# A change to a kernel

A Trainium2 kernel in Tile for eight cores. Each change is traced through the code before it is run; then its result is given, and at the end why.

## The inputs

From the reference program:

~~~python
D_MODEL = 1024
BATCH = 1
SEQ = 256
DEPTH = 1
MEM_LEN = 256
DA_HEADS = 4
DA_QK_DIM = 64
DA_V_DIM = 2 * DA_QK_DIM
DA_QK_WIDTH = DA_HEADS * 2 * DA_QK_DIM
DA_WIDTH = DA_HEADS * DA_V_DIM
Q_BLOCK = 128
HG_HEADS = 4
HG_K = 128
HG_V = 128
HG_WIDTH = HG_HEADS * HG_K
HG_CHUNK = 64
CA_HEADS = 4
CA_DIM = 128
CA_WIDTH = CA_HEADS * CA_DIM
N_BRANCH = 3
IN_WIDTHS = (DA_QK_WIDTH, DA_QK_WIDTH, DA_WIDTH,
             HG_WIDTH, HG_WIDTH, HG_HEADS * HG_V, HG_HEADS * HG_V,
             CA_WIDTH, N_BRANCH * D_MODEL)
IN_TOTAL = sum(IN_WIDTHS)
N_EXPERTS = 16
N_GROUPS = 4
EXPERTS_PER_GROUP = N_EXPERTS // N_GROUPS
TOP_K = 2
D_EXPERT = 512
EPS = 1e-6
kernel_name = "hybrid_diffattn_hgrn2_memxattn_groupmoe"
_drawn_inputs = setup_float32
def setup_float32(seed: int = 0) -> dict:
    key = jax.random.key(0)
    ks = jax.random.split(key, 20)
    f32 = jnp.float32
    D = D_MODEL
    n = lambda k, shape, s: jax.random.normal(k, shape, f32) * s
    return {
        "x": n(ks[0], (BATCH, SEQ, D), 1.0),
        "mem": n(ks[1], (BATCH, MEM_LEN, D), 1.0),
        "g_mix": 1.0 + n(ks[2], (DEPTH, D), 0.02),
        "w_in": n(ks[3], (DEPTH, D, IN_TOTAL), D ** -0.5),
        "da_lambda": n(ks[4], (DEPTH, 4, DA_QK_DIM), 0.1),
        "da_sub_g": 1.0 + n(ks[5], (DEPTH, DA_V_DIM), 0.02),
        "hg_lower_bounds": n(ks[6], (DEPTH, HG_WIDTH), 0.1),
        "hg_out_g": 1.0 + n(ks[7], (DEPTH, HG_V), 0.02),
        "g_mem": 1.0 + n(ks[8], (DEPTH, D), 0.02),
        "w_mem_kv": n(ks[9], (DEPTH, D, 2 * CA_WIDTH), D ** -0.5),
        "w_branch": n(ks[10], (DEPTH, N_BRANCH, DA_WIDTH, D), DA_WIDTH ** -0.5),
        "w_out": n(ks[11], (DEPTH, D, D), 0.5 * D ** -0.5),
        "g_ffn": 1.0 + n(ks[12], (DEPTH, D), 0.02),
        "w_router": n(ks[13], (D, N_EXPERTS), D ** -0.5),
        "router_bias": n(ks[14], (N_EXPERTS,), 0.01),
        "w_exp_gate": n(ks[15], (DEPTH, N_EXPERTS, D, D_EXPERT), D ** -0.5),
        "w_exp_up": n(ks[16], (DEPTH, N_EXPERTS, D, D_EXPERT), D ** -0.5),
        "w_exp_down": n(ks[17], (DEPTH, N_EXPERTS, D_EXPERT, D), 0.5 * D_EXPERT ** -0.5),
        "g_final": 1.0 + n(ks[18], (D,), 0.02),
    }
def setup_float32(seed=0):
    import zlib
    import numpy as np
    out = dict(_drawn_inputs(seed))
    spreads = {}
    factors = {'da_lambda': 58.724,
     'hg_out_g': 20.341,
     'g_mem': 8.0,
     'g_final': 8.447,
     'da_sub_g': 5.471,
     'g_ffn': 3.359}
    for name, (base, spread) in spreads.items():
        noise = np.random.default_rng([zlib.crc32(name.encode()), seed]).standard_normal(out[name].shape)
        drawn = base * np.exp(spread * noise) if base else spread * noise
        out[name] = __import__('jax').numpy.asarray(drawn.astype(out[name].dtype))
    for name, factor in factors.items():
        out[name] = (out[name] * factor).astype(out[name].dtype)
    return out
def setup_inputs():
    return {k: jnp.asarray(v).astype(jnp.bfloat16) for k, v in setup_float32(0).items()}
~~~

## The kernel

This version passes the check below. Parts that the changes do not touch are left out, as marked.

~~~python
import numpy as np
import ml_dtypes
from contextlib import ExitStack
from concourse import mybir
import concourse.bass as bass
from concourse.masks import make_identity
BF = mybir.dt.bfloat16
F32 = mybir.dt.float32
U32 = mybir.dt.uint32
ALU = mybir.AluOpType
ACT = mybir.ActivationFunctionType
AX = mybir.AxisListType
GROUPS = [list(range(8))]
EPS = 1e-6
NEG = -1e30
BIG = 1e30
ALL = ("core_a", "core_b", "hbm")
CAP = 64
OFF = 1024
def input_shard_spec():
    return {
        "w_branch": (None, None, None, ALL),
        "w_exp_gate": (None, ALL, None, None),
        "w_exp_up": (None, ALL, None, None),
        "w_exp_down": (None, ALL, None, None),
    }
SHARE = {"xsrc": "shl8", "w_d0": "hhl8", "w_d1": "shl8", "zs": "xt", "dS": "st", "hs": "st", "gt": "hho8", "ysel": "hE", "xs0": "hK", "h2T": "hkk", "aT": "hlf", "x3": "hvv", "PT": "hD", "mgH": "q0"}
# ... lines 28 to 60 left out
def kernel(tc, ins, outs):
# ... lines 62 to 64 left out
    NS = shared_np.shape[1]
# ... lines 66 to 69 left out
    pid = nc.partition_id()
    head = pid // 2
    role = pid % 2
    with ExitStack() as ctx:
        cp = ctx.enter_context(tc.sbuf_pool(name="const", bufs=1))
# ... lines 75 to 77 left out
        pm = ctx.enter_context(tc.psum_pool(name="pm", bufs=3))
        pa = ctx.enter_context(tc.psum_pool(name="pa", bufs=3))
        def sb(shape, dt, name):
            return ap.tile(shape, dt, name=name, tag=SHARE.get(name, name))
# ... lines 82 to 86 left out
        xt = sb([128, 2, 1024], BF, "xt")
        ld(out=xt[:, 0], in_=x[0:128, :])
        grow = cp.tile([8, 3, 128], BF, name="grow")
        gcol = cp.tile([128, 3, 8], BF, name="gcol")
        g8 = gcol[:, 2]
        nc.scalar.dma_start(out=grow[:, 0], in_=ins["g_mix"][0].rearrange("(k p) -> k p", p=128))
        ld(out=xt[:, 1], in_=x[128:256, :])
        cs = cp.tile([128, NS], F32, name="cs")
        def wload(dst, src, off):
            return ld(out=dst, in_=src[:, :, bass.ds(off, 128)])
        def wtile(src, off, name):
            t = wp.tile([128, 8, 128], BF, name=name)
            if src is not None:
                wload(t[:], src, off)
            return t
# ... lines 102 to 107 left out
        BR = (1, 0, 2)
# ... lines 109 to 113 left out
        for arm in tc.Switch({mybir.EngineType.SP: role}, 2):
            ld(out=st[:], in_=(mem if arm else x).rearrange("(t p) d -> p t d", p=128))
            ld(out=grow[:, 1], in_=ins["g_mem" if arm else "g_mix"][0].rearrange("(k p) -> k p", p=128))
            wload(w_gt[0][:], w_in, 4096 + BR[0] * 1024 + pid * 128)
            wload(w_k[:], w_kv if arm else w_in, (0 if arm else 512) + head * 128)
            wload(w_v[:], w_kv if arm else w_in, (512 if arm else 1024) + head * 128)
        pc = cp.tile([128, 6], F32, name="pc")
        ld(out=pc[:], in_=percore_d[bass.ds(pid, 1)].rearrange("o p f -> p (o f)"))
        bias = cp.tile([128, 2, 256], BF, name="bias")
        ld(out=cs[:, 128:256], in_=shared_d[:, 128:256])
        ld(out=bias[:], in_=bias_d[bass.ds(pid, 1)].rearrange("o p j f -> p (o j) f"))
        masks = cp.tile([128, 512], BF, name="masks")
        ld(out=masks[:], in_=masks_d[:, :])
        lamt = cp.tile([128, 4, 64], BF, name="lamt")
        ld(out=lamt[:], in_=ins["da_lambda"][0:1].to_broadcast([128, 4, 64]))
        gd = cp.tile([128, 2], BF, name="gd")
        ld(out=gd[:, 0:1], in_=ins["da_sub_g"][0].rearrange("(p o) -> p o", o=1))
        ld(out=gd[:, 1:2], in_=ins["hg_out_g"][0].rearrange("(p o) -> p o", o=1))
        w_gt += [wtile(w_in, 4096 + BR[b] * 1024 + pid * 128, f"w_gt{b}") for b in (1, 2)]
        w_br = wp.tile([128, 12, 128], BF, name="w_br")
        ld(out=w_br[:], in_=ins["w_branch"][0].rearrange("b (h p) n -> p (b h) n", p=128))
        w_o = wp.tile([128, 8, 1024], BF, name="w_o")
        ld(out=cs[:, 256:], in_=shared_d[:, 256:])
        ld(out=grow[:, 2], in_=ins["g_ffn"][0].rearrange("(k p) -> k p", p=128))
        g4 = cp.tile([4, 256], BF, name="g4")
        ld(out=g4[:], in_=ins["g_final"][:].rearrange("(q f) -> q f", q=4))
        w_rt = wp.tile([128, 8, 16], BF, name="w_rt")
        ld(out=w_rt[:], in_=ins["w_router"].rearrange("(k p) e -> p k e", p=128))
        rb = cp.tile([32, 16], BF, name="rb")
        ld(out=rb[:], in_=ins["router_bias"][:].unsqueeze(0).to_broadcast([32, 16]))
        w_g = wp.tile([128, 2, 8, 512], BF, name="w_g")
        w_u = wp.tile([128, 2, 8, 512], BF, name="w_u")
        w_d = []
        chunks = []
        def after(i, j):
            tc.add_manual_dep(i.ins, j.ins.name, mybir.DependencyInfo(mybir.DependencyClass.Sync, mybir.DependencyReason.DATA), reason="pace")
        def sources():
            v = ins["w_out"][0].rearrange("(k p) n -> p k n", p=128)
            for q in range(4):
                yield w_o[:, q * 2:q * 2 + 2], v[:, q * 2:q * 2 + 2]
            for e in range(2):
                for wt, nm in ((w_g, "w_exp_gate"), (w_u, "w_exp_up")):
# ... lines 156 to 165 left out
        wsrc = sources()
        def load_next(n, dep=None):
            for _ in range(n):
                i = ld(**dict(zip(("out", "in_"), next(wsrc))))
                if dep is not None:
                    after(i, dep)
                chunks.append(i)
        load_next(7)
        o = 0
        def take(n):
            nonlocal o
            o += n
            return cs[:, o - n:o]
        ident = take(128)
# ... lines 180 to 184 left out
        halfc = pc[:, 0:1]
        yall = [sb([128, 8, 2, 128], BF, n) for n in ("yallH", "yallA0", "yallA1")]
        mrcv = sb([128, 8, 64], BF, "mrcv")
        hall = sb([128, 2, 2, 4, 128], BF, "hall")
        call = sb([128, 2, 16], F32, "call")
        zr = sb([128, 8, 256], BF, "zr")
        oall = [sb([128, 4, 256], BF, f"oall{t}") for t in range(2)]
        shared = [t[:] for t in yall] + [mrcv[:], hall[:], call[:], zr[:]] + [t[:] for t in oall]
        cc = ctx.enter_context(tc.collective(replica_groups=GROUPS, shared_outs=shared, sems=14))
        sems = list(cc.sems)
        def bcast8(dst, src, **pat):
            rs = sems.pop(0)
            inc = cc.remote_dma_broadcast_einops(dst, src, remote_sem=rs, **pat)
            return lambda: cc.wait_inc(rs, inc, acquire=[dst])
        ctx.enter_context(tc.manual_schedule(engines={mybir.EngineType.PE, mybir.EngineType.DVE, mybir.EngineType.Activation, mybir.EngineType.Pool}))
        V, G, A, T = nc.vector, nc.gpsimd, nc.scalar, nc.tensor
        wz = cp.tile([128, 512], BF, name="wz")
        V.memset(wz[:], 0.0)
        identb = cp.tile([128, 128], BF, name="identb")
        make_identity(nc, identb[:])
        mhalf = cp.tile([128, 1], F32, name="mhalf")
        G.memset(mhalf[:], -0.5)
        ones_ = cp.tile([128, 128], F32, name="ones")
        G.memset(ones_[:], 1.0)
        ones = ones_[:]
        AT = sb([128, 6, 128], F32, "hAT")
        G.memset(AT[:, 4], 0.0)
        def warm(n):
            psw = pt.tile([128, 512], F32, name="psw", tag="pt")
            for i in range(n):
                T.matmul(psw[:], lhsT=wz[:, 0:128], rhs=wz[:], start=True, stop=True)
        def rsq_ts(dst, ss, n, mul=1.0):
            V.tensor_scalar(out=dst, in0=ss, scalar1=mul / n, scalar2=mul * EPS, op0=ALU.mult, op1=ALU.add)
        def rsq_pow(dst):
            G.tensor_tensor(out=dst, in0=dst, in1=mhalf[0:dst.shape[0]].to_broadcast(list(dst.shape)), op=ALU.pow)
        def gscale(out_, in_, s):
            G.tensor_scalar(out=out_, in0=in_, scalar1=s, scalar2=0.0, op0=ALU.mult, op1=ALU.add)
        def square(src, ss, scale=1.0):
            junk = ap.tile([128, 1024], BF, name="junk", tag="junk", bufs=2)
            n = src.shape[1]
            A.activation(junk[:, 0:n], src, ACT.Square, accum_out=ss, scale=scale)
        class Split:
            def __init__(self, src, hi, lo, g, name):
                self.src, self.hi, self.lo, self.g, self.name = src, hi, lo, g, name
                self.ps, self.prod = {}, []
            def tr(self, j, c):
                self.ps[j, c] = (pa if c else pt).tile([128, 4, 128], BF, name="ps_t", tag="pa" if c else "pt")
                for k in range(c * 4, c * 4 + 4):
                    T.transpose(self.ps[j, c][:, k - c * 4], self.src[:, j, k * 128:(k + 1) * 128], identb[:])
            def mul(self, j, c):
                sl = slice(c * 4, c * 4 + 4)
                if c == 0:
                    self.prod.append(ap.tile([128, 8, 128], F32, name="prod_" + self.name, tag="prod", bufs=2))
                V.tensor_tensor(out=self.prod[j][:, sl], in0=self.ps[j, c][:], in1=self.g[:, sl].unsqueeze(2).to_broadcast([128, 4, 128]), op=ALU.mult)
            def high(self, j, c):
                sl = slice(c * 4, c * 4 + 4)
                A.copy(self.hi[:, sl, j], self.prod[j][:, sl])
            def low(self, j, c, eng):
                sl = slice(c * 4, c * 4 + 4)
                eng.tensor_tensor(out=self.lo[:, sl, j], in0=self.prod[j][:, sl], in1=self.hi[:, sl, j], op=ALU.subtract)
        def mmT(ps, w, a, q):
            for k in range(8):
                T.matmul(ps, lhsT=w[:, k], rhs=a[q][:, k], start=(k == 0 and q == 0), stop=(k == 7 and q == 1))
        def mmN(ps, w, a, j, q):
            for k in range(8):
                T.matmul(ps, lhsT=a[q][:, k] if j is None else a[q][:, k, j], rhs=w[:, k], start=(k == 0 and q == 0 and not j), stop=(k == 7 and q == 1 and j != 0))
        def bc_diag(r, name):
            dg = ap.tile([128, 2, 128], F32, name="dg_" + name, tag="dg", bufs=1)
            gscale(dg[:, 0], ident, r[:, 0:1])
            V.tensor_scalar(out=dg[:, 1], in0=ident, scalar1=r[:, 1:2], scalar2=None, op0=ALU.mult)
            return dg
        def bc_mm(dg):
            ps = pt.tile([128, 2, 128], F32, name="ps_bc", tag="pt")
            T.matmul(ps[:], lhsT=ones, rhs=dg[:], start=True, stop=True)
            return ps
# ... lines 260 to 265 left out
        R = sb([128, 2, 128], F32, "R")
# ... lines 267 to 272 left out
        X = Split(xt, hx[0], hx[1], gcol[:, 0], "x")
        Y = Split(st, hs_[0], hs_[1], gcol[:, 1], "s")
        def gains(i):
            psg = pt.tile([128, 8], BF, name="ps_gc", tag="pt")
            T.transpose(psg[:], grow[:, i], identb[0:8, 0:8])
            V.tensor_copy(out=gcol[:, i], in_=psg[:])
# ... lines 279 to 295 left out
        psf = pm.tile([128, 256], F32, name="ps_f", tag="pm")
        psi = pm.tile([128, 2, 128], F32, name="ps_i", tag="pm")
# ... lines 298 to 308 left out
        V.tensor_tensor(out=z[:], in0=psf[:], in1=Rf, op=ALU.mult)
        V.tensor_copy(out=Ro[:], in_=R[:, bass.ds(role, 1), :].rearrange("p o t -> p (o t)"))
        V.tensor_copy(out=ro[:], in_=rcol[:, bass.ds(role, 1)])
# ... lines 312 to 314 left out
        G.tensor_scalar(out=kk[:], in0=th[:], scalar1=-0.25, scalar2=0.25, op0=ALU.mult, op1=ALU.add)
        kko = sb([128, 128], F32, "hkko")
        G.tensor_copy(out=kko[:], in_=kk[:, bass.ds(role * 128, 128)])
        thc = sb([128, 256], F32, "hthc")
        V.tensor_scalar(out=thc[:], in0=th[:], scalar1=-0.99999988, scalar2=None, op0=ALU.max)
# ... lines 320 to 323 left out
        G.tensor_copy(out=vo[:], in_=vv[:, bass.ds(role, 1), :].rearrange("p o t -> p (o t)"))
        psq_ = pm.tile([128, 128], F32, name="ps_hq", tag="pm")
# ... lines 326 to 328 left out
        V.tensor_tensor(out=zq[:], in0=psq_[:], in1=Ro[:], op=ALU.mult)
# ... lines 330 to 332 left out
        psg_ = pm.tile([128, 128], F32, name="ps_hg", tag="pm")
# ... lines 334 to 340 left out
        V.tensor_scalar(out=gz[:], in0=psg_[:], scalar1=ro[:], scalar2=None, op0=ALU.mult)
# ... lines 342 to 345 left out
        V.scalar_tensor_tensor(out=qq[:], in0=eq[:], scalar=1.0, in1=zq[:], op0=ALU.add, op1=ALU.mult)
        V.scalar_tensor_tensor(out=sg[:], in0=sg[:], scalar=1.0, in1=gz[:], op0=ALU.add, op1=ALU.mult)
# ... lines 348 to 355 left out
        junk = ap.tile([128, 1024], BF, name="junk", tag="junk", bufs=2)
# ... lines 357 to 364 left out
        def gates(n):
            for _ in range(min(n, len(gq))):
                b, q, k = gq.pop(0)
                if q == 0 and k == 0:
                    gps[b] = (pm if b else pt).tile([128, 256], F32, name="ps_gt", tag="pm" if b else "pt")
                T.matmul(gps[b][:], lhsT=w_gt[b][:, k], rhs=hx[q][:, k], start=(k == 0 and q == 0), stop=(k == 7 and q == 1))
        def gate_out(b):
            V.tensor_tensor(out=gt[:, b], in0=gps[b][:], in1=Rf, op=ALU.mult)
            A.activation(gt[:, b], gt[:, b], ACT.Tanh, scale=0.5)
        psqa = pm.tile([128, 256], F32, name="ps_q", tag="pm")
# ... lines 375 to 383 left out
        V.tensor_tensor(out=q0[:], in0=psqa[:], in1=Rf, op=ALU.mult)
        qm = sb([128, 2, 256], F32, "qm")
        psk = pm.tile([128, 256], F32, name="ps_k", tag="pm")
        psv = pm.tile([128, 2, 128], F32, name="ps_v", tag="pm")
# ... lines 388 to 390 left out
        gdf = cp.tile([128, 2], F32, name="gdf")
        lp = cp.tile([128, 2, 64], F32, name="lp")
        lsum = cp.tile([128, 2], F32, name="lsum")
        lexp = cp.tile([128, 2], F32, name="lexp")
        nlam = cp.tile([128, 1], F32, name="nlam")
        G.tensor_tensor(out=lp[:], in0=lamt[:, 0:4:2, :], in1=lamt[:, 1:4:2, :], op=ALU.mult)
        lfo = sb([128, 128], F32, "hlfo")
        V.tensor_copy(out=lfo[:], in_=lf[:, bass.ds(role * 128, 128)])
        bo = sb([128, 128], F32, "hbo")
        V.tensor_tensor_scan(out=bo[:], data0=lfo[:], data1=lfo[:], initial=0.0, op0=ALU.add, op1=ALU.bypass)
        b1 = sb([128, 128], F32, "hb1")
        V.tensor_tensor_scan(out=b1[:], data0=lf[:, 0:128], data1=lf[:, 0:128], initial=0.0, op0=ALU.add, op1=ALU.bypass)
        D = sb([128, 5, 128], F32, "hD")
        for l, hf in enumerate((64, 32, 16, 8, 4)):
            v = bo[:].rearrange("p (n w) -> p n w", w=max(2 * hf, 8))
            w = v.shape[2]
            (G if l in (0, 2) else V).tensor_tensor(
                out=D[:, l].rearrange("p (n w) -> p n w", w=w), in0=v,
                in1=v[:, :, hf - 1:hf].to_broadcast([128, 128 // w, w]), op=ALU.subtract)
        for m in range(2):
            gscale(qm[:, m], q0[:], pc[:, 1 + m:2 + m])
        G.tensor_scalar(out=gdf[:, 0:1], in0=gd[:, 0:1], scalar1=pc[:, 4:5], scalar2=halfc, op0=ALU.mult, op1=ALU.add)
        gscale(gdf[:, 1:2], gd[:, 1:2], 0.5)
        V.tensor_reduce(out=lsum[:], in_=lp[:], axis=AX.X, op=ALU.add)
        mmT(psk[:], w_k, hs_, 1)
        psbs = bc_mm(dgs)
        for j in range(2):
            mmN(psv[:, j], w_v, hs_, j, 1)
        E = sb([128, 4, 128], F32, "hE")
        Q = sb([128, 6, 128], F32, "hQ")
        K = sb([128, 6, 128], F32, "hK")
        A.activation(D[:, 0:4], D[:, 0:4], ACT.Abs)
        A.copy(Rs[:], psbs[:])
        A.activation(E[:], D[:, 0:4], ACT.Exp, scale=-1.0)
        kT = sb([128, 256], F32, "kT")
        V.tensor_tensor(out=kT[:], in0=psk[:], in1=Rs[:].rearrange("p a b -> p (a b)"), op=ALU.mult)
        A.activation(K[:, 4], D[:, 4], ACT.Exp, scale=-1.0)
        A.activation(lexp[:], lsum[:], ACT.Exp)
        A.activation(K[:, 5], b1[:], ACT.Exp, bias=b1[:, 127:128], scale=-1.0)
        A.activation(Q[:, 4], D[:, 4], ACT.Exp)
        A.activation(Q[:, 5], bo[:], ACT.Exp)
        G.tensor_tensor(out=K[:, 0:4], in0=E[:], in1=kko[:].unsqueeze(1).to_broadcast([128, 4, 128]), op=ALU.mult)
        G.tensor_tensor(out=K[:, 4], in0=K[:, 4], in1=kko[:], op=ALU.mult)
        G.tensor_tensor(out=K[:, 5], in0=K[:, 5], in1=kk[:, 0:128], op=ALU.mult)
        av = sb([128, 2, 128], F32, "av")
        for j in range(2):
            A.activation(av[:, j], psv[:, j], ACT.Copy, scale=rs_[:, j:j + 1])
        S = sb([128, 2, 2, 256], F32, "dS")
        mx = sb([128, 2, 2], F32, "dmx")
        l2 = sb([128, 2, 2], F32, "dl2")
        psS = []
        V.tensor_tensor(out=Q[:, 0:4], in0=E[:], in1=qq[:].unsqueeze(1).to_broadcast([128, 4, 128]), op=ALU.mult)
        for j in range(2):
            psS.append(pa.tile([128, 2, 256], F32, name="psS", tag="pa"))
            T.matmul(psS[j][:], lhsT=identb[:], rhs=bias[:, j].unsqueeze(1).to_broadcast([128, 2, 256]), start=True, stop=False)
            for m in range(2):
                T.matmul(psS[j][:, m], lhsT=qm[:, m, j * 128:(j + 1) * 128], rhs=kT[:], start=False, stop=(m == 1))
            V.tensor_reduce(out=mx[:, j], in_=psS[j][:], axis=AX.X, op=ALU.max, negate=True)
            for m in range(2):
                A.activation(S[:, j, m], psS[j][:, m], ACT.Exp, bias=mx[:, j, m:m + 1], accum_out=l2[:, j, m:m + 1])
            if j == 0:
                V.tensor_tensor(out=Q[:, 4], in0=Q[:, 4], in1=qq[:], op=ALU.mult)
                V.scalar_tensor_tensor(out=Q[:, 5], in0=Q[:, 5], scalar=halfc, in1=qq[:], op0=ALU.mult, op1=ALU.mult)
        G.tensor_tensor(out=nlam[:], in0=lexp[:, 1:2], in1=lexp[:, 0:1], op=ALU.subtract)
        G.tensor_scalar(out=nlam[:], in0=nlam[:], scalar1=1.0, scalar2=-0.2, op0=ALU.mult, op1=ALU.add)
        gscale(nlam[:], nlam[:], pc[:, 3:4])
        psA = pa.tile([128, 4, 128], F32, name="psA", tag="pa")
        for l in range(4):
            T.matmul(psA[:, l], lhsT=K[:, l], rhs=Q[:, l], start=True, stop=True)
        psB = pa.tile([128, 2, 128], F32, name="psB", tag="pa")
        for l in range(2):
            T.matmul(psB[:, l], lhsT=K[:, 4 + l], rhs=Q[:, 4 + l], start=True, stop=True)
        V.tensor_tensor(out=AT[:, 0:4], in0=psA[:], in1=masks[:].rearrange("p (a b) -> p a b", a=4), op=ALU.mult)
        V.copy_predicated(AT[:, 4], dmask.bitcast(U32), psB[:, 0])
        A.copy(AT[:, 5], psB[:, 1])
        qselb = cp.tile([4, 128], BF, name="qselb")
        G.tensor_copy(out=qselb[:], in_=qsel[0:4])
        w_rf = wp.tile([128, 8, 16], F32, name="w_rf")
        G.tensor_copy(out=w_rf[:], in_=w_rt[:])
        rbp = cp.tile([32, 16], F32, name="rbp")
        G.tensor_scalar(out=rbp[:], in0=rb[:], scalar1=1.0, scalar2=0.5, op0=ALU.mult, op1=ALU.add)
        pick = cp.tile([128, 16], BF, name="pick")
        G.tensor_copy(out=pick[:], in_=identb[:, bass.ds(pid * 16, 16)])
        x2pad = sb([128, 8, 128], F32, "x2pad")
        G.memset(x2pad[:], 0.0)
        m1 = sb([32, 8], F32, "m1")
        G.memset(m1[:], NEG)
        ltrib = cp.tile([128, 128], BF, name="ltrib")
        G.tensor_copy(out=ltrib[:], in_=ltri)
        onesb = cp.tile([128, 128], BF, name="onesb")
        G.tensor_copy(out=onesb[:], in_=ones)
        offb = cp.tile([128, 128], BF, name="offb")
        gscale(offb[:], ident, -float(OFF))
        li = sb([128, 2, 2], F32, "dli")
        V.reciprocal(li[:], l2[:])
        rat = sb([128, 2], F32, "drat")
        V.scalar_tensor_tensor(out=rat[:], in0=li[:, :, 1], scalar=nlam[:], in1=l2[:, :, 0], op0=ALU.mult, op1=ALU.mult)
        for j in range(2):
            V.scalar_tensor_tensor(out=S[:, j, 0], in0=S[:, j, 1], scalar=rat[:, j:j + 1], in1=S[:, j, 0], op0=ALU.mult, op1=ALU.add)
        pso = pa.tile([128, 128], F32, name="pso", tag="pa")
        def hg_out(ls):
            for l in ls:
                T.matmul(pso[:], lhsT=AT[:, l], rhs=vv[:, 0] if l == 5 else vo[:], start=(l == 0), stop=(l == 5))
        gates(3)
        hg_out(range(4))
        gates(2)
        pvt = [pa.tile([128, 2, 128], F32, name="pvt0", tag="pa"), pt.tile([128, 2, 128], F32, name="pvt1", tag="pt")]
        PT = sb([128, 2, 2, 128], F32, "PT")
        for j in range(2):
            for c in range(2):
                T.transpose(pvt[j][:, c], S[:, j, 0, c * 128:(c + 1) * 128], ident)
        hg_out(range(4, 6))
        V.tensor_copy(out=PT[:, 0], in_=pvt[0][:])
        A.copy(PT[:, 1], pvt[1][:])
        ssh = sb([128, 1], F32, "ssh")
        square(pso[:], ssh[:])
        rsq_ts(ssh[:], ssh[:], 128)
        rsq_pow(ssh[:])
        pvo = pa.tile([128, 2, 128], F32, name="pvo", tag="pa")
        for j in range(2):
            for c in range(2):
                T.matmul(pvo[:, j], lhsT=PT[:, j, c], rhs=av[:, c], start=(c == 0), stop=(c == 1))
        gates(4)
        yb = sb([128, 128], F32, "yb")
        V.scalar_tensor_tensor(out=yb[:], in0=pso[:], scalar=ssh[:], in1=sg[:], op0=ALU.mult, op1=ALU.mult)
        ssa = sb([128, 2], F32, "ssa")
        for j in range(2):
            square(pvo[:, j], ssa[:, j:j + 1], scale=li[:, j, 0:1])
        ysrc = sb([128, 3, 2, 128], BF, "ysrc")
        psth = pa.tile([128, 128], F32, name="psth", tag="pa")
        T.transpose(psth[:], yb[:], ident)
        rsq_ts(ssa[:], ssa[:], 128)
        G.tensor_tensor(out=ssa[:], in0=ssa[:], in1=pc[:, 5:6].to_broadcast([128, 2]), op=ALU.pow)
        V.tensor_scalar(out=ysrc[:, 0, 0], in0=psth[:], scalar1=gdf[:, 1:2], scalar2=None, op0=ALU.mult)
        V.scalar_tensor_tensor(out=ysrc[:, 0, 1], in0=psth[:], scalar=gdf[:, 1:2], in1=ysrc[:, 0, 0], op0=ALU.mult, op1=ALU.subtract)
        got_h = bcast8(yall[0][:], ysrc[:, 0], repeat="R p h f -> S p R h f")
        gates(11)
        ya = sb([128, 2, 128], F32, "ya")
        psta = [pa.tile([128, 128], F32, name="psta0", tag="pa"), pt.tile([128, 128], F32, name="psta1", tag="pt")]
        for j in range(2):
            V.tensor_scalar(out=ya[:, j], in0=pvo[:, j], scalar1=ssa[:, j:j + 1], scalar2=li[:, j, 0:1], op0=ALU.mult, op1=ALU.mult)
            T.transpose(psta[j][:], ya[:, j], ident)
            A.activation(ysrc[:, 1 + j, 0], psta[j][:], ACT.Copy, scale=gdf[:, 0:1])
        for j in range(2):
            V.scalar_tensor_tensor(out=ysrc[:, 1 + j, 1], in0=psta[j][:], scalar=gdf[:, 0:1], in1=ysrc[:, 1 + j, 0], op0=ALU.mult, op1=ALU.subtract)
        gate_out(0)
        gates(12)
        gate_out(1)
        gates(48)
        gate_out(2)
        got_h()
        got_a = [bcast8(yall[1 + j][:], ysrc[:, 1 + j], repeat="R p h f -> S p R h f") for j in range(2)]
        psb = pt.tile([128, 2, 128], F32, name="ps_b", tag="pt")
        for h in range(4):
            for q in range(2):
                bm = T.matmul(psb[:], lhsT=w_br[:, 4 + h], rhs=yall[0][:, 2 * h:2 * h + 2, q, :],
                         start=(h == 0 and q == 0), stop=(h == 3 and q == 1))
        load_next(4, bm)
        mgH = sb([128, 256], F32, "mgH")
        V.scalar_tensor_tensor(out=mgH[:], in0=gt[:, 0], scalar=1.0, in1=psb[:].rearrange("p a b -> p (a b)"), op0=ALU.add, op1=ALU.mult)
        mh = sb([128, 8, 2, 2, 16], BF, "mh")
        psbs_ = []
        for t in range(2):
            got_a[t]()
            psbs_.append([pt.tile([128, 128], F32, name="ps_b", tag="pt"),
                          (pa if t else pm).tile([128, 128], F32, name="ps_c", tag="pa" if t else "pm")])
            for b in range(2):
                for h in range(4):
                    for q in range(2):
                        T.matmul(psbs_[t][b][:], lhsT=w_br[:, b * 8 + h], rhs=yall[1 + t][:, 2 * h + b, q, :],
                                      start=(h == 0 and q == 0), stop=(h == 3 and q == 1))
        for t in range(2):
            tsl = slice(t * 128, (t + 1) * 128)
            mg = sb([128, 3, 128], F32, f"mg{t}")
            V.scalar_tensor_tensor(out=mg[:, 0], in0=gt[:, 1, tsl], scalar=1.0, in1=psbs_[t][0][:], op0=ALU.add, op1=ALU.mult)
            V.tensor_tensor(out=mg[:, 0], in0=mg[:, 0], in1=mgH[:, tsl], op=ALU.add)
            V.scalar_tensor_tensor(out=mg[:, 1], in0=gt[:, 2, tsl], scalar=1.0, in1=psbs_[t][1][:], op0=ALU.add, op1=ALU.mult)
            tok = lambda v: v.rearrange("p (s a) -> p s a", a=16)
            V.tensor_tensor(out=mh[:, :, 0, t], in0=tok(mg[:, 0]), in1=tok(mg[:, 1]), op=ALU.add)
            V.tensor_tensor(out=mg[:, 2], in0=mg[:, 0], in1=mg[:, 1], op=ALU.add)
            i_mh = V.tensor_tensor(out=mh[:, :, 1, t], in0=tok(mg[:, 2]), in1=mh[:, :, 0, t], op=ALU.subtract)
        got_m = bcast8(mrcv[:], mh[:].rearrange("p s h t a -> p (s h t a)"), rearrange="R p (S x) -> S p R x", sizes={"S": 8, "x": 64})
        load_next(7, i_mh)
        gains(2)
        psq = pt.tile([128, 256], F32, name="psq", tag="pt")
        T.matmul(psq[:], lhsT=qselb[:], rhs=g4[:], start=True, stop=True)
        gP = cp.tile([128, 256], F32, name="gf")
        A.copy(gP[:], psq[:])
        psR = pa.tile([128, 8, 2, 16], F32, name="psR", tag="pa")
        for q in range(8):
            for t in range(2):
                T.matmul(psR[:, q, t], lhsT=xt[:, t, q * 128:(q + 1) * 128], rhs=pick[:], start=True, stop=True)
        xo = sb([128, 8, 32], F32, "xo")
        A.copy(xo[:], psR[:].rearrange("p q t a -> p q (t a)"))
        warm(7)
        got_m()
        x2T = sb([128, 8, 32], F32, "x2T")
        x2g = sb([128, 8, 32], F32, "x2g")
        sq = sb([128, 8, 32], F32, "sq")
        psX = [pm.tile([128, 4, 64], F32, name="psX", tag="pm") for h in range(2)]
        pstk = [pa.tile([32, 4, 128], F32, name="ps_tk", tag="pa") for h in range(2)]
        psn32 = pt.tile([32, 1], F32, name="psn32", tag="pt")
        for h in range(2):
            sl = slice(h * 4, h * 4 + 4)
            for q in range(4):
                for r in range(8):
                    T.matmul(psX[h][:, q], lhsT=w_o[:, r, (h * 4 + q) * 128:(h * 4 + q + 1) * 128], rhs=mrcv[:, r], start=(r == 0), stop=(r == 7))
            for p in range(2):
                V.scalar_tensor_tensor(out=x2T[:, sl], in0=psX[h][:, :, p * 32:(p + 1) * 32], scalar=0.5, in1=x2T[:, sl] if p else xo[:, sl],
                                       op0=ALU.mult, op1=ALU.add)
            A.activation(sq[:, sl], x2T[:, sl], ACT.Square)
            V.tensor_tensor(out=x2g[:, sl], in0=x2T[:, sl], in1=g8[:, sl].unsqueeze(2).to_broadcast([128, 4, 32]), op=ALU.mult)
        for q in range(8):
            if q == 4:
                for k in range(4):
                    T.transpose(pstk[0][:, k], x2g[:, k], ident)
            T.matmul(psn32[:], lhsT=sq[:, q], rhs=ones[:, 0:1], start=(q == 0), stop=(q == 7))
        r32 = sb([32, 1], F32, "r32")
        rp = sb([32, 1], F32, "rp")
        rsq_ts(r32[:], psn32[:], 1024, mul=4.0)
        rsq_pow(r32[:])
        psl = pt.tile([32, 16], F32, name="psl", tag="pt")
        for q in range(8):
            T.matmul(psl[:], lhsT=x2g[:, q], rhs=w_rf[:, q], start=(q == 0), stop=(q == 7))
        for k in range(4):
            T.transpose(pstk[1][:, k], x2g[:, 4 + k], ident)
        for q in range(4):
            rows = lambda v: v.rearrange("p j (t r) -> p j t r", t=2)
            G.tensor_copy(out=rows(x2pad[:, q * 2:q * 2 + 2])[:, :, :, q * 16:q * 16 + 16], in_=rows(x2T[:, q * 2:q * 2 + 2]))
        V.tensor_scalar(out=rp[:], in0=r32[:], scalar1=2.0, scalar2=None, op0=ALU.mult)
        psP = pm.tile([128, 256], F32, name="psP", tag="pm")
        for h in range(2):
            for q in range(4):
                T.matmul(psP[:, h * 128:(h + 1) * 128], lhsT=x2pad[:, q * 2 + h], rhs=ident, start=(q == 0), stop=(q == 3))
        warm(2)
        sc = sb([32, 16], F32, "sc")
        A.activation(sc[:], psl[:], ACT.Tanh, scale=r32[:])
        nr32 = sb([32, 1], F32, "nr32")
        V.tensor_scalar(out=nr32[:], in0=r32[:], scalar1=-2.0, scalar2=None, op0=ALU.mult)
        sel = sb([32, 4, 4], F32, "sel")
        i_sel = V.scalar_tensor_tensor(out=sel[:].rearrange("p a b -> p (a b)"), in0=sc[:], scalar=0.5, in1=rbp[:], op0=ALU.mult, op1=ALU.add)
        se = sb([32, 4, 4], F32, "se")
        sef = se[:].rearrange("p a b -> p (a b)")
        A.activation(sef, psl[:], ACT.Exp, scale=nr32[:])
        V.tensor_reduce(out=m1[:, 0:4], in_=sel[:], axis=AX.X, op=ALU.max)
        h2b = sb([32, 2, 512], BF, "h2b")
        got_hall = []
        for h in range(2):
            A.activation(h2b[:, h], pstk[h][:].rearrange("p a b -> p (a b)"), ACT.Copy, scale=rp[:])
            got_hall.append(bcast8(hall[:, h].rearrange("p t k f -> p t (k f)"), h2b[:, h], repeat="R (t a) f -> S (R a) t f", sizes={"a": 16, "t": 2}))
        junk = ap.tile([128, 1024], BF, name="junk", tag="junk", bufs=2)
        A.activation(junk[:, 0:1], mhalf[:], ACT.Silu)
        V.tensor_scalar(out=sef, in0=sef, scalar1=1.0, scalar2=1e36, op0=ALU.add, op1=ALU.min)
        sel2 = sb([32, 4, 4], F32, "sel2")
        V.match_replace(out=sel2[:].rearrange("p a b -> p (a b)"), in_to_replace=m1[:], in_values=sel[:].rearrange("p a b -> p (a b)"), imm_value=NEG)
        V.reciprocal(sef, sef)
        m2 = sb([32, 4], F32, "m2")
        V.tensor_reduce(out=m2[:], in_=sel2[:], axis=AX.X, op=ALU.max)
        gs = sb([32, 4], F32, "gs")
        V.tensor_tensor(out=gs[:], in0=m1[:, 0:4], in1=m2[:], op=ALU.add)
        eqm = sb([32, 4, 4], F32, "eqm")
        V.tensor_tensor(out=eqm[:], in0=sel[:], in1=m2[:].unsqueeze(2).to_broadcast([32, 4, 4]), op=ALU.is_ge)
        gm = sb([32, 1], F32, "gm")
        V.tensor_reduce(out=gm[:], in_=gs[:], axis=AX.X, op=ALU.max)
        V.tensor_tensor(out=eqm[:], in0=eqm[:], in1=se[:], op=ALU.mult)
        cw = sb([32, 4, 4], F32, "cw")
        load_next(10, V.scalar_tensor_tensor(out=cw[:], in0=gs[:].unsqueeze(2).to_broadcast([32, 4, 4]), scalar=gm[:], in1=eqm[:],
                                            op0=ALU.is_ge, op1=ALU.mult))
        got_call = bcast8(call[:], cw[:].rearrange("p a b -> p (a b)"), repeat="R (t a) e -> S (R a) t e", sizes={"a": 16, "t": 2})
        x2 = sb([128, 256], F32, "x2")
        A.copy(x2[:], psP[:])
        for got in got_hall:
            got()
        got_call()
        mskb = sb([128, 2, 2], BF, "mskb")
        V.tensor_scalar(out=mskb[:], in0=call[:, :, bass.ds(pid * 2, 2)], scalar1=0.0, scalar2=None, op0=ALU.is_gt)
        cmyb = sb([128, 2, 2], BF, "cmyb")
        wsum = sb([128, 2], F32, "wsum")
        psp = pt.tile([128, 2, 2], F32, name="psp", tag="pt")
        T.matmul(psp[:], lhsT=ltrib[:], rhs=mskb[:], start=True, stop=False)
        T.matmul(psp[:], lhsT=offb[:], rhs=mskb[:], start=False, stop=False)
        T.matmul(psp[:, 1], lhsT=onesb[:], rhs=mskb[:, 0], start=False, stop=True)
        cnt = sb([1, 2, 2], F32, "cnt")
        psc = pa.tile([1, 2, 2], F32, name="psc", tag="pa")
        T.matmul(psc[:], lhsT=onesb[:, 0:1], rhs=mskb[:], start=True, stop=True)
        warm(1)
        zs = sb([128, 2, 1024], BF, "zs")
        sel1 = sb([128, 2, 2, CAP], BF, "sel1")
# ... lines 679 to 683 left out
        def gather(slot, pools):
            V.tensor_tensor(out=sel1[:].rearrange("p t e c -> p (t e) c"), in0=iota.unsqueeze(1).to_broadcast([128, 4, CAP]),
                            in1=slot.rearrange("p t e -> p (t e)").unsqueeze(2).to_broadcast([128, 4, CAP]), op=ALU.is_equal)
            n = 8 // len(pools)
            psg_ = [p.tile([128, n, 128], F32, name="ps_g", tag=tag) for p, tag in pools]
# ... lines 689 to 692 left out
            pst2 = pt.tile([128, 2, 128], BF, name="ps_sc", tag="pt")
            for t in range(2):
                T.transpose(pst2[:, t], sel1[:, t].rearrange("p e c -> p (e c)"), identb[:])
            return [(hs[:, c * n:(c + 1) * n].rearrange("p a b c -> p (a b c)"), psg_[c][:].rearrange("p a b -> p (a b)"))
                    for c in range(len(pools))] + [(scT[:], pst2[:])]
        def slot_weights():
            psw_ = pt.tile([128, 1], F32, name="ps_cw", tag="pt")
            for e in range(2):
                for t in range(2):
                    T.matmul(psw_[e * CAP:(e + 1) * CAP, :], lhsT=sel1[:, t, e], rhs=cmyb[:, t, e:e + 1], start=(t == 0), stop=(t == 1))
            return wslot[:], psw_[:]
        slots = sb([128, 2, 2], F32, "slots")
        over = sb([1, 2], mybir.dt.int32, "over")
        for n, (dst, src) in enumerate(gather(psp[:], [(pm, "pm")] * 3 + [(pa, "pa")])):
            if n in (1, 3):
                A.copy(dst, src)
            else:
                V.tensor_copy(out=dst, in_=src)
        V.tensor_reduce(out=wsum[:], in_=call[:], axis=AX.X, op=ALU.add)
        V.reciprocal(wsum[:], wsum[:])
        V.tensor_tensor(out=cmyb[:], in0=call[:, :, bass.ds(pid * 2, 2)], in1=wsum[:].unsqueeze(2).to_broadcast([128, 2, 2]), op=ALU.mult)
        V.tensor_copy(out=slots[:], in_=psp[:])
        V.tensor_copy(out=cnt[:], in_=psc[:])
        V.tensor_tensor(out=cnt[:, 0], in0=cnt[:, 0], in1=cnt[:, 1], op=ALU.add)
        V.tensor_scalar(out=over[:], in0=cnt[:, 0], scalar1=float(CAP) + 0.5, scalar2=None, op0=ALU.is_ge)
        V.tensor_tensor(out=over[:, 0:1], in0=over[:, 0:1], in1=over[:, 1:2], op=ALU.max)
        COLS = [(0, 256), (256, 512), (512, 768), (768, 896), (896, 1024)]
        psd = [(p.tile([128, b - a], F32, name=f"ps_d{c}", tag=tag)) for c, ((a, b), (p, tag)) in enumerate(zip(COLS, [(pm, "pm")] * 3 + [(pt, "pt")] * 2))]
        for e, fs in ((0, range(4)), (1, range(2)), (1, range(2, 4))):
            psg = pa.tile([128, 2, len(fs), CAP], F32, name="psg", tag="pa")
# ... lines 723 to 729 left out
            ex = ap.tile([128, 4, CAP], F32, name="ex", tag="ex", bufs=2)
            A.activation(ex[:, 0:len(fs)], psg[:, 0], ACT.Silu)
            V.tensor_tensor(out=aT[:, e, fs[0]:fs[-1] + 1], in0=ex[:, 0:len(fs)], in1=psg[:, 1], op=ALU.mult)
        def down(c, fs):
            for f in fs:
                for e in range(2):
                    T.matmul(psd[c][e * CAP:(e + 1) * CAP, :], lhsT=aT[:, e, f], rhs=w_d[e][:, f, slice(*COLS[c])], start=(f == 0), stop=(f == 3))
        zpool = [(pa, "pa"), (pa, "pa"), (pa, "pa"), (pm, "pm"), (pm, "pm"), (pt, "pt"), (pa, "pa"), (pa, "pa")]
        def weigh(c):
            y_ = ysel[:, slice(*COLS[c])]
            if c % 2:
                A.activation(y_, psd[c][:], ACT.Copy, scale=wslot[:])
            else:
                V.tensor_scalar(out=y_, in0=psd[c][:], scalar1=wslot[:], scalar2=None, op0=ALU.mult)
        def scatter(c):
            for t in range(2):
                p, tag = zpool.pop(0)
                ps = p.tile([128, 256], F32, name="ps_z", tag=tag)
                T.matmul(ps[:], lhsT=scT[:, t], rhs=ysel[:, c * 256:(c + 1) * 256], start=True, stop=True)
                (A.copy if t else V.tensor_copy)(zs[:, t, c * 256:(c + 1) * 256], ps[:])
# ... lines 750 to 763 left out
        with tc.If(more > 0, preferred_fallthrough_block=False):
            am = ap.tile([128, 512], BF, name="am", tag="mg0")
            ex = ap.tile([128, 512], F32, name="exm", tag="exm")
            with tc.For_i(0, 256 // CAP - 1):
# ... lines 768 to 771 left out
                psgu = [pm.tile([128, 512], F32, name="ps_gu", tag="pm") for j in range(2)]
# ... lines 773 to 778 left out
                psa_ = pt.tile([128, 4, 2, CAP], BF, name="ps_a", tag="pt")
# ... lines 780 to 782 left out
                psd = [pm.tile([128, 512], F32, name="ps_dx", tag="pm") for c in range(2)]
# ... lines 784 to 789 left out
                for t in range(2):
                    for c in range(2):
                        z_ = zs[:, t, c * 512:(c + 1) * 512]
                        ps = pa.tile([128, 512], F32, name="ps_z", tag="pa")
# ... lines 794 to 796 left out
        psz = [pm.tile([128, 128], F32, name="psz", tag="pm") for h in range(2)]
# ... lines 798 to 806 left out
        psn3 = pt.tile([128, 1], F32, name="psn3", tag="pt")
# ... lines 808 to 812 left out
        V.tensor_tensor(out=x3[:, hsl[0]], in0=psz[0][:], in1=gP[:, hsl[0]], op=ALU.mult)
        rsq_ts(r3[:], psn3[:], 1024)
        rsq_pow(r3[:])
        V.tensor_tensor(out=x3[:, hsl[1]], in0=psz[1][:], in1=gP[:, hsl[1]], op=ALU.mult)
        ob = sb([128, 256], BF, "ob")
        V.tensor_scalar(out=ob[:], in0=x3[:], scalar1=r3[:], scalar2=None, op0=ALU.mult)
# ... lines 819 to 824 left out
~~~

## The check

Each version is built for the chip and then run in the instruction-level simulator with its race detector on. The run must end, and the outputs must be finite and agree with the reference within bounds. A version can fail by a data race, a semaphore race, a deadlock, NaN or inf, wrong values, a read of memory that it has not written, or a refusal by the build. The simulator fills memory that was never written with NaN and refuses most reads of bytes that still belong to an earlier tile. Tile gives a tile its slot at its first write; tiles of one tag take their slots in the order in which the code first writes them, while other ready work may be reordered; a deadlock over slots is found when the kernel is built. The race detector takes semaphore waits and drains, with what follows from them, as order. Queue order serves between TensorE's matmuls and transposes, except in the row-tile case below; on another engine it does not order a compute instruction's write after an earlier compute instruction's read, whatever the distance. It also counts as data races, when nothing orders them, two engines on one PSUM bank and 32-partition quadrant, reads included; two matmuls from different row tiles of one tiling mode into one bank and quadrant; and two Pool instructions in which different Q7 cores both read or both write the same 16 partitions, the cores being counted from each operand's start partition. A wait on an engine's compute instruction covers its earlier compute instructions. Most reads of SBUF or PSUM bytes last written under another tensor's name are refused, padding included.

## Change 1, to the kernel above

~~~diff
--- before.py
+++ after.py
@@ -170,7 +170,7 @@
                 if dep is not None:
                     after(i, dep)
                 chunks.append(i)
-        load_next(7)
+        load_next(6)
         o = 0
         def take(n):
             nonlocal o
@@ -469,8 +469,10 @@
         G.tensor_copy(out=w_rf[:], in_=w_rt[:])
         rbp = cp.tile([32, 16], F32, name="rbp")
         G.tensor_scalar(out=rbp[:], in0=rb[:], scalar1=1.0, scalar2=0.5, op0=ALU.mult, op1=ALU.add)
-        pick = cp.tile([128, 16], BF, name="pick")
-        G.tensor_copy(out=pick[:], in_=identb[:, bass.ds(pid * 16, 16)])
+        pick = cp.tile([128, 2, 32], BF, name="pick")
+        G.memset(pick[:], 0.0)
+        for t in range(2):
+            gscale(pick[:, t, t * 16:t * 16 + 16], identb[:, bass.ds(pid * 16, 16)], 2.0)
         x2pad = sb([128, 8, 128], F32, "x2pad")
         G.memset(x2pad[:], 0.0)
         m1 = sb([32, 8], F32, "m1")
@@ -491,31 +493,29 @@
         def hg_out(ls):
             for l in ls:
                 T.matmul(pso[:], lhsT=AT[:, l], rhs=vv[:, 0] if l == 5 else vo[:], start=(l == 0), stop=(l == 5))
-        gates(3)
-        hg_out(range(4))
-        gates(2)
+        gates(4)
+        hg_out(range(6))
         pvt = [pa.tile([128, 2, 128], F32, name="pvt0", tag="pa"), pt.tile([128, 2, 128], F32, name="pvt1", tag="pt")]
         PT = sb([128, 2, 2, 128], F32, "PT")
         for j in range(2):
             for c in range(2):
                 T.transpose(pvt[j][:, c], S[:, j, 0, c * 128:(c + 1) * 128], ident)
-        hg_out(range(4, 6))
         V.tensor_copy(out=PT[:, 0], in_=pvt[0][:])
         A.copy(PT[:, 1], pvt[1][:])
         ssh = sb([128, 1], F32, "ssh")
         square(pso[:], ssh[:])
         rsq_ts(ssh[:], ssh[:], 128)
         rsq_pow(ssh[:])
-        pvo = pa.tile([128, 2, 128], F32, name="pvo", tag="pa")
+        pvo = [pa.tile([128, 128], F32, name="pvo0", tag="pa"), pm.tile([128, 128], F32, name="pvo1", tag="pm")]
         for j in range(2):
             for c in range(2):
-                T.matmul(pvo[:, j], lhsT=PT[:, j, c], rhs=av[:, c], start=(c == 0), stop=(c == 1))
+                T.matmul(pvo[j][:], lhsT=PT[:, j, c], rhs=av[:, c], start=(c == 0), stop=(c == 1))
         gates(4)
         yb = sb([128, 128], F32, "yb")
         V.scalar_tensor_tensor(out=yb[:], in0=pso[:], scalar=ssh[:], in1=sg[:], op0=ALU.mult, op1=ALU.mult)
         ssa = sb([128, 2], F32, "ssa")
         for j in range(2):
-            square(pvo[:, j], ssa[:, j:j + 1], scale=li[:, j, 0:1])
+            square(pvo[j][:], ssa[:, j:j + 1], scale=li[:, j, 0:1])
         ysrc = sb([128, 3, 2, 128], BF, "ysrc")
         psth = pa.tile([128, 128], F32, name="psth", tag="pa")
         T.transpose(psth[:], yb[:], ident)
@@ -528,24 +528,24 @@
         ya = sb([128, 2, 128], F32, "ya")
         psta = [pa.tile([128, 128], F32, name="psta0", tag="pa"), pt.tile([128, 128], F32, name="psta1", tag="pt")]
         for j in range(2):
-            V.tensor_scalar(out=ya[:, j], in0=pvo[:, j], scalar1=ssa[:, j:j + 1], scalar2=li[:, j, 0:1], op0=ALU.mult, op1=ALU.mult)
+            V.tensor_scalar(out=ya[:, j], in0=pvo[j][:], scalar1=ssa[:, j:j + 1], scalar2=li[:, j, 0:1], op0=ALU.mult, op1=ALU.mult)
             T.transpose(psta[j][:], ya[:, j], ident)
             A.activation(ysrc[:, 1 + j, 0], psta[j][:], ACT.Copy, scale=gdf[:, 0:1])
         for j in range(2):
-            V.scalar_tensor_tensor(out=ysrc[:, 1 + j, 1], in0=psta[j][:], scalar=gdf[:, 0:1], in1=ysrc[:, 1 + j, 0], op0=ALU.mult, op1=ALU.subtract)
+            i_y = V.scalar_tensor_tensor(out=ysrc[:, 1 + j, 1], in0=psta[j][:], scalar=gdf[:, 0:1], in1=ysrc[:, 1 + j, 0], op0=ALU.mult, op1=ALU.subtract)
         gate_out(0)
         gates(12)
         gate_out(1)
         gates(48)
         gate_out(2)
         got_h()
+        load_next(6, i_y)
         got_a = [bcast8(yall[1 + j][:], ysrc[:, 1 + j], repeat="R p h f -> S p R h f") for j in range(2)]
         psb = pt.tile([128, 2, 128], F32, name="ps_b", tag="pt")
         for h in range(4):
             for q in range(2):
-                bm = T.matmul(psb[:], lhsT=w_br[:, 4 + h], rhs=yall[0][:, 2 * h:2 * h + 2, q, :],
+                T.matmul(psb[:], lhsT=w_br[:, 4 + h], rhs=yall[0][:, 2 * h:2 * h + 2, q, :],
                          start=(h == 0 and q == 0), stop=(h == 3 and q == 1))
-        load_next(4, bm)
         mgH = sb([128, 256], F32, "mgH")
         V.scalar_tensor_tensor(out=mgH[:], in0=gt[:, 0], scalar=1.0, in1=psb[:].rearrange("p a b -> p (a b)"), op0=ALU.add, op1=ALU.mult)
         mh = sb([128, 8, 2, 2, 16], BF, "mh")
@@ -567,39 +567,36 @@
             V.scalar_tensor_tensor(out=mg[:, 1], in0=gt[:, 2, tsl], scalar=1.0, in1=psbs_[t][1][:], op0=ALU.add, op1=ALU.mult)
             tok = lambda v: v.rearrange("p (s a) -> p s a", a=16)
             V.tensor_tensor(out=mh[:, :, 0, t], in0=tok(mg[:, 0]), in1=tok(mg[:, 1]), op=ALU.add)
-            V.tensor_tensor(out=mg[:, 2], in0=mg[:, 0], in1=mg[:, 1], op=ALU.add)
+            i_mg = V.tensor_tensor(out=mg[:, 2], in0=mg[:, 0], in1=mg[:, 1], op=ALU.add)
             i_mh = V.tensor_tensor(out=mh[:, :, 1, t], in0=tok(mg[:, 2]), in1=mh[:, :, 0, t], op=ALU.subtract)
         got_m = bcast8(mrcv[:], mh[:].rearrange("p s h t a -> p (s h t a)"), rearrange="R p (S x) -> S p R x", sizes={"S": 8, "x": 64})
-        load_next(7, i_mh)
+        load_next(8, i_mg)
         gains(2)
         psq = pt.tile([128, 256], F32, name="psq", tag="pt")
         T.matmul(psq[:], lhsT=qselb[:], rhs=g4[:], start=True, stop=True)
         gP = cp.tile([128, 256], F32, name="gf")
         A.copy(gP[:], psq[:])
-        psR = pa.tile([128, 8, 2, 16], F32, name="psR", tag="pa")
+        psX = [pm.tile([128, 4, 32], F32, name="psX", tag="pm") for h in range(2)]
         for q in range(8):
             for t in range(2):
-                T.matmul(psR[:, q, t], lhsT=xt[:, t, q * 128:(q + 1) * 128], rhs=pick[:], start=True, stop=True)
-        xo = sb([128, 8, 32], F32, "xo")
-        A.copy(xo[:], psR[:].rearrange("p q t a -> p q (t a)"))
-        warm(7)
+                T.matmul(psX[q // 4][:, q % 4], lhsT=xt[:, t, q * 128:(q + 1) * 128], rhs=pick[:, t], start=(t == 0 and q % 4 == 0), stop=False)
+        warm(5)
         got_m()
         x2T = sb([128, 8, 32], F32, "x2T")
         x2g = sb([128, 8, 32], F32, "x2g")
         sq = sb([128, 8, 32], F32, "sq")
-        psX = [pm.tile([128, 4, 64], F32, name="psX", tag="pm") for h in range(2)]
         pstk = [pa.tile([32, 4, 128], F32, name="ps_tk", tag="pa") for h in range(2)]
         psn32 = pt.tile([32, 1], F32, name="psn32", tag="pt")
         for h in range(2):
             sl = slice(h * 4, h * 4 + 4)
             for q in range(4):
                 for r in range(8):
-                    T.matmul(psX[h][:, q], lhsT=w_o[:, r, (h * 4 + q) * 128:(h * 4 + q + 1) * 128], rhs=mrcv[:, r], start=(r == 0), stop=(r == 7))
-            for p in range(2):
-                V.scalar_tensor_tensor(out=x2T[:, sl], in0=psX[h][:, :, p * 32:(p + 1) * 32], scalar=0.5, in1=x2T[:, sl] if p else xo[:, sl],
-                                       op0=ALU.mult, op1=ALU.add)
-            A.activation(sq[:, sl], x2T[:, sl], ACT.Square)
-            V.tensor_tensor(out=x2g[:, sl], in0=x2T[:, sl], in1=g8[:, sl].unsqueeze(2).to_broadcast([128, 4, 32]), op=ALU.mult)
+                    for p in range(2):
+                        T.matmul(psX[h][:, q], lhsT=w_o[:, r, (h * 4 + q) * 128:(h * 4 + q + 1) * 128], rhs=mrcv[:, r, p * 32:(p + 1) * 32],
+                                 start=False, stop=(q == 3 and r == 7 and p == 1))
+            A.activation(sq[:, sl], psX[h][:], ACT.Square, scale=0.5)
+            V.tensor_tensor(out=x2g[:, sl], in0=psX[h][:], in1=g8[:, sl].unsqueeze(2).to_broadcast([128, 4, 32]), op=ALU.mult)
+            A.copy(x2T[:, sl], psX[h][:])
         for q in range(8):
             if q == 4:
                 for k in range(4):
@@ -607,7 +604,7 @@
             T.matmul(psn32[:], lhsT=sq[:, q], rhs=ones[:, 0:1], start=(q == 0), stop=(q == 7))
         r32 = sb([32, 1], F32, "r32")
         rp = sb([32, 1], F32, "rp")
-        rsq_ts(r32[:], psn32[:], 1024, mul=4.0)
+        rsq_ts(r32[:], psn32[:], 1024, mul=16.0)
         rsq_pow(r32[:])
         psl = pt.tile([32, 16], F32, name="psl", tag="pt")
         for q in range(8):
@@ -616,7 +613,7 @@
             T.transpose(pstk[1][:, k], x2g[:, 4 + k], ident)
         for q in range(4):
             rows = lambda v: v.rearrange("p j (t r) -> p j t r", t=2)
-            G.tensor_copy(out=rows(x2pad[:, q * 2:q * 2 + 2])[:, :, :, q * 16:q * 16 + 16], in_=rows(x2T[:, q * 2:q * 2 + 2]))
+            gscale(rows(x2pad[:, q * 2:q * 2 + 2])[:, :, :, q * 16:q * 16 + 16], rows(x2T[:, q * 2:q * 2 + 2]), 0.5)
         V.tensor_scalar(out=rp[:], in0=r32[:], scalar1=2.0, scalar2=None, op0=ALU.mult)
         psP = pm.tile([128, 256], F32, name="psP", tag="pm")
         for h in range(2):
@@ -654,7 +651,7 @@
         V.tensor_reduce(out=gm[:], in_=gs[:], axis=AX.X, op=ALU.max)
         V.tensor_tensor(out=eqm[:], in0=eqm[:], in1=se[:], op=ALU.mult)
         cw = sb([32, 4, 4], F32, "cw")
-        load_next(10, V.scalar_tensor_tensor(out=cw[:], in0=gs[:].unsqueeze(2).to_broadcast([32, 4, 4]), scalar=gm[:], in1=eqm[:],
+        load_next(8, V.scalar_tensor_tensor(out=cw[:], in0=gs[:].unsqueeze(2).to_broadcast([32, 4, 4]), scalar=gm[:], in1=eqm[:],
                                             op0=ALU.is_ge, op1=ALU.mult))
         got_call = bcast8(call[:], cw[:].rearrange("p a b -> p (a b)"), repeat="R (t a) e -> S (R a) t e", sizes={"a": 16, "t": 2})
         x2 = sb([128, 256], F32, "x2")
~~~

### Trace

1. Hunks in order.
 - `load_next(7)` becomes `load_next(6)`. The later calls become 6, 8 and 8, paced by `i_y`, `i_mg` and the `cw` instruction.
 - `pick` grows to [128, 2, 32]: memset, then two scaled Pool writes.
 - `gates(3)`, `gates(2)` and the split `hg_out` become `gates(4)` and `hg_out(range(6))`.
 - `pvo` becomes two tiles, one in `pa` and one in `pm`, and its readers follow.
 - `bm` goes; `i_y` and `i_mg` are named.
 - `psR` and `xo` go. `psX` becomes [128, 4, 32], is first written before `got_m()`, and is seeded by x; `warm(7)` becomes `warm(5)`.
 - `x2T`, `x2g` and `sq` read `psX` directly. `mul=16.0` and a 0.5 in the `x2pad` writes rescale.

2. Loads. Do the counts exhaust the generator too soon? Before: 7+4+7+10 = 28. After: 6+6+8+8 = 28, with cumulative counts 6, 12, 20, 28. The tail of `sources` is left out, but the same 28 chunks are drawn in the same order. The first four are `w_o`, all in the first call, so `w_o` has its writers long before `psX` reads it. `i_y` is set in a loop that runs twice, so it is the j=1 instruction, traced before the call; `i_mg` is likewise from t=1. Each new wait points backwards to a DVE instruction that needs no later load. `w_d0` shares tag `hhl8`, but the second call stands after `gates(48)`, so any such chunk still follows the gate matmuls in the code. No cycle appears.

3. `pick`. The Pool memset covers all 64 columns, then t=0 writes columns 0-15 of its half and t=1 columns 16-31, each 2·identb. All start at partition 0, so each core stays on its own partitions; Tile tracks the overlapping writes. SBUF bf16 input and output suit Pool, and 2.0 is exact in bf16. Every byte is written before PE reads.

4. Gates, counted by hand. The list `gq` is left out; `gates` shows 16 products per b (q 0-1, k 0-7). Printed calls before `gate_out(1)`: formerly 3+2+4+11+12 = 32, now 4+4+11+12 = 31. Does `gate_out(1)` read `gps[1]` one product early? If the list is b-major and no left-out line calls `gates`, then yes: item 31, (b=1, q=1, k=7), is issued by `gates(48)` after the read. Lines 375-383 and 388-390 come after the definition and are left out, so an earlier call there cannot be excluded; one earlier product would suffice. `gate_out(0)` needs 16 and has 19.

5. What would follow in the bad case? The missing term is w_gt[1][:, 7] times `hx[1]`, and `Split.low` makes `hx[1]` the bf16 residual of the gain-scaled x. Its size is about 2^-9 of x, over one eighth of the contraction, so the gate argument moves by roughly 1e-4 and tanh by less. That is far below bf16 output resolution. In the numbers it could only matter by turning a near-tied expert choice. The PSUM skill page says that the hardware allows a synchronised read of a partial sum in mid group. The late matmul is ordered after the read by Tile, and nothing rereads that tile. So this place leaves a risk.

6. `hg_out(range(6))`. `AT[:, 4]` is memset, then predicated from `psB`; `AT[:, 5]` is copied by ACT. All are traced earlier. PE merely waits sooner. No producer of AT needs a later PE instruction, so no hang.

7. Slots of `pm`, three in all. Printed order: `psqa`, `psk`, `psv`, `pvo1`, `gps[1]`, `gps[2]`, `ps_c`, `psX` twice, `psP`. `pvo1` takes the slot that `q0` freed, `gps[1]` that of `psk` after `kT`, `gps[2]` that of `psv` after `av`. `ps_c` takes `pvo1`'s after `ya`. The two `psX` take the gate slots, freed by `gate_out(1)` and `gate_out(2)`, both earlier. `psP` takes `ps_c`'s, freed by the t=0 merge. Were `gps[1]` begun earlier, three live tiles would still fit. In `pa`, `pvo0` replaces `pvo`, and `psR` is gone. No slot cycle.

8. `pvo`. Each half has its own bank, start at c=0 and stop at c=1. ACT squares it, then DVE reads with `ssa` as scalar, which depends on that square. Ordered.

9. `psX` bits. Does a later start wipe a partial sum? For h=0, (q=0, t=0) starts and clears the bank; t=1 accumulates on columns 0-31; q=1, t=0 finds clear bits and overwrites, t=1 adds; q=3 likewise. q=4 is `psX[1]`, q%4==0, with its own start. The Trainium skill's PSUM page gives exactly this idiom: start on the first matmul in a bank, disjoint columns after. The 64 `w_o` products per h·q set, with p=0 and p=1, are all start=False and accumulate; the last, q=3, r=7, p=1, stops. `warm` uses `pt`, another bank.

10. Columns. `mrcv` holds 64 as (h, t, a), so p·32 picks the high or low part in (t, a) order, matching `pick[:, t]` at t*16+a. The zero half adds zero. Result: 2·x plus the projection, twice the old `x2T`.

11. Scales. `sq` = (0.5·2x2)² = x2², unchanged. With `mul=16`, `r32` halves to 0.25/rms; `x2g` doubles; so `psl*r32`, `nr32`, and `rp` times `pstk` are unchanged. `x2pad` gets 0.5·`x2T`, the old value. Left-out tail readers of `x2T` are not visible; `x2` comes from `psP`.

12. Bank collision on `psX[h]`? ACT reads for `sq`, DVE for `x2g`, ACT for `x2T`, with no data dependence. Tile's bank tracker serializes two engines on one bank within a tensor. PE on `psX[1]` uses another bank. Closed.

13. `gscale` on `x2pad`: [128, 2, 2, 16] on both sides, SBUF, Pool, partition 0 start; same shape as the former copy, after the memset. `xo` has no remaining reader, and `xt` still has its reads before `zs`.

14. Weighing. The riskiest new access is the mixed accumulation in `psX`, closed by `start=(t == 0 and q % 4 == 0)`. The one open item is the 31 against 32 gate count, which depends on left-out lines. The expectation is that the version passes.

Verdict before the run: it passes the check (chance of passing: 77 in 100).

### Result

The version passed the check.

## Why change 1 passed

A near version was refused by the build:

~~~text
AssertionError: tensor_tensor: in0 and in1 cannot both be in PSUM; an instruction reads at most one non-scalar input from PSUM (copy one to SBUF first)
~~~

From that version to this one:

~~~diff
--- before.py
+++ after.py
@@ -470,5 +470,5 @@
         rbp = cp.tile([32, 16], F32, name="rbp")
         G.tensor_scalar(out=rbp[:], in0=rb[:], scalar1=1.0, scalar2=0.5, op0=ALU.mult, op1=ALU.add)
-        pick = cp.tile([128, 2, 64], BF, name="pick")
+        pick = cp.tile([128, 2, 32], BF, name="pick")
         G.memset(pick[:], 0.0)
         for t in range(2):
@@ -577,8 +577,8 @@
         gP = cp.tile([128, 256], F32, name="gf")
         A.copy(gP[:], psq[:])
-        psX = [pm.tile([128, 4, 64], F32, name="psX", tag="pm") for h in range(2)]
+        psX = [pm.tile([128, 4, 32], F32, name="psX", tag="pm") for h in range(2)]
         for q in range(8):
             for t in range(2):
-                T.matmul(psX[q // 4][:, q % 4], lhsT=xt[:, t, q * 128:(q + 1) * 128], rhs=pick[:, t], start=(t == 0), stop=False)
+                T.matmul(psX[q // 4][:, q % 4], lhsT=xt[:, t, q * 128:(q + 1) * 128], rhs=pick[:, t], start=(t == 0 and q % 4 == 0), stop=False)
         warm(5)
         got_m()
@@ -592,8 +592,10 @@
             for q in range(4):
                 for r in range(8):
-                    T.matmul(psX[h][:, q], lhsT=w_o[:, r, (h * 4 + q) * 128:(h * 4 + q + 1) * 128], rhs=mrcv[:, r], start=False, stop=(r == 7))
-            V.tensor_tensor(out=x2T[:, sl], in0=psX[h][:, :, 0:32], in1=psX[h][:, :, 32:64], op=ALU.add)
-            A.activation(sq[:, sl], x2T[:, sl], ACT.Square, scale=0.5)
-            V.tensor_tensor(out=x2g[:, sl], in0=x2T[:, sl], in1=g8[:, sl].unsqueeze(2).to_broadcast([128, 4, 32]), op=ALU.mult)
+                    for p in range(2):
+                        T.matmul(psX[h][:, q], lhsT=w_o[:, r, (h * 4 + q) * 128:(h * 4 + q + 1) * 128], rhs=mrcv[:, r, p * 32:(p + 1) * 32],
+                                 start=False, stop=(q == 3 and r == 7 and p == 1))
+            A.activation(sq[:, sl], psX[h][:], ACT.Square, scale=0.5)
+            V.tensor_tensor(out=x2g[:, sl], in0=psX[h][:], in1=g8[:, sl].unsqueeze(2).to_broadcast([128, 4, 32]), op=ALU.mult)
+            A.copy(x2T[:, sl], psX[h][:])
         for q in range(8):
             if q == 4:
~~~

The riskiest place is the sum that now grows inside `psX`. The seed from x, the high half and the low half of `mrcv` must all land in one 32-column group per q, so that each reader takes a single PSUM operand.

The near version kept 64 columns and added the halves with `V.tensor_tensor(out=x2T[:, sl], in0=psX[h][:, :, 0:32], in1=psX[h][:, :, 32:64], op=ALU.add)`. Both inputs lie in PSUM, and its message refuses exactly that. The PSUM page of the Trainium skill gives the same rule: one tensor input from PSUM, a second being read as zeros. Here the add is done by `rhs=mrcv[:, r, p * 32:(p + 1) * 32]` for both p. The remaining vector read pairs `psX[h][:]` with `g8`, which is in SBUF, and the other two readers are single-input ACT instructions.

The accumulation holds because `start=(t == 0 and q % 4 == 0)` clears each bank once, before any product in it; the four q groups use disjoint columns, and every later matmul has start=False. Scales agree: `pick` holds 2, `sq` uses 0.5, `mul=16.0` halves `r32`, and `x2pad` takes 0.5.

On a chip. No chip run of this version is shown, and a pass in the simulator leaves that open.

The trace in hindsight. Steps 9 to 11 decided it: one start per bank, matching columns, and scales that cancel. Step 12 looked at the new readers of `psX` for bank order only; it did not state that each has one PSUM input, the rule the near version broke.

Step 4's printed counts recount correctly: 32 before, 31 after, ahead of `gate_out(1)`. Whether a gate product is late rests on left-out lines. Step 5's error size is an estimate, not run. Step 2 also leaves the tail of `sources` unseen, though 28 against 28 is right.

Two statements are false, though neither changes the verdict. Step 9 counts 64 `w_o` products per h·q set; there are 16 (eight r, two p), and 64 per h. Step 11 lists `nr32` as unchanged; it halves with `r32`, and only its product with the doubled `psl` is unchanged.

To carry over. When a sum moves from the Vector engine into PSUM accumulation, check that each remaining Vector instruction has at most one PSUM tensor input, and that one start per bank and 32-partition quadrant precedes all column groups that are open there at once.
